# A change to a kernel

A Trainium2 kernel in Tile. Each change is traced through the code before it is run; then its result is given, and at the end why.

## The inputs

From the reference program:

~~~python
D_MODEL = 2048
BATCH = 1
SEQ = 256
DEPTH = 2
CHUNK = 64
N_LEFT_CHUNKS = 8
BAND = (N_LEFT_CHUNKS + 1) * CHUNK
HEAD_DIM = 64
N_HEADS = D_MODEL // HEAD_DIM
D_FF = 4 * D_MODEL
N_A_LAYERS = DEPTH // 2
N_B_LAYERS = DEPTH - N_A_LAYERS
DECAY_LORA = 96
ICLR_LORA = 96
GATE_LORA = 256
REL_CLIP = 256
RMS_EPS = 1e-6
GN_EPS = 64e-5
kernel_name = "rwkv7_yoco_chunk_band_attn_adaln"
_drawn_inputs = setup_inputs
def setup_inputs(seed: int = 0) -> dict:
    key = jax.random.key(seed)
    ks = iter(jax.random.split(key, 64))
    D = D_MODEL
    nrm = lambda shape, s: jax.random.normal(next(ks), shape, jnp.float32) * s
    nA, nB, L = N_A_LAYERS, N_B_LAYERS, DEPTH
    return {
        "x": nrm((BATCH, SEQ, D), 1.0),
        "c": nrm((BATCH, D), 1.0),
        "w_ada": nrm((L, D, 6 * D), 0.5 * D ** -0.5),
        "b_ada": nrm((L, 6 * D), 0.01),
        "g_mix": 1.0 + nrm((L, D), 0.02),
        "g_mlp": 1.0 + nrm((L, D), 0.02),
        "w_up": nrm((L, D, D_FF), D ** -0.5),
        "w_down": nrm((L, D_FF, D), D_FF ** -0.5),
        "rwkv_mu": jax.random.uniform(next(ks), (nA, 6, D), jnp.float32),
        "rwkv_w_r": nrm((nA, D, D), D ** -0.5),
        "rwkv_w_k": nrm((nA, D, D), D ** -0.5),
        "rwkv_w_v": nrm((nA, D, D), D ** -0.5),
        "rwkv_w_o": nrm((nA, D, D), D ** -0.5),
        "rwkv_w0": -1.0 + nrm((nA, D), 0.5),
        "rwkv_w1": nrm((nA, D, DECAY_LORA), D ** -0.5),
        "rwkv_w2": nrm((nA, DECAY_LORA, D), 0.5 * DECAY_LORA ** -0.5),
        "rwkv_a0": nrm((nA, D), 0.5),
        "rwkv_a1": nrm((nA, D, ICLR_LORA), D ** -0.5),
        "rwkv_a2": nrm((nA, ICLR_LORA, D), 0.5 * ICLR_LORA ** -0.5),
        "rwkv_g1": nrm((nA, D, GATE_LORA), D ** -0.5),
        "rwkv_g2": nrm((nA, GATE_LORA, D), GATE_LORA ** -0.5),
        "rwkv_k_k": 0.85 + nrm((nA, D), 0.05),
        "rwkv_k_a": 1.0 + nrm((nA, D), 0.05),
        "rwkv_r_k": nrm((nA, N_HEADS, HEAD_DIM), 0.1),
        "rwkv_ln_w": 1.0 + nrm((nA, D), 0.02),
        "rwkv_ln_b": nrm((nA, D), 0.01),
        "attn_w_q": nrm((nB, D, D), D ** -0.5),
        "attn_w_o": nrm((nB, D, D), D ** -0.5),
        "attn_rel_bias": nrm((nB, N_HEADS, 2 * REL_CLIP + 1), 0.5),
        "w_ada_kv": nrm((D, 2 * D), 0.5 * D ** -0.5),
        "b_ada_kv": nrm((2 * D,), 0.01),
        "g_kv": 1.0 + nrm((D,), 0.02),
        "w_k_shared": nrm((D, D), D ** -0.5),
        "w_v_shared": nrm((D, D), D ** -0.5),
        "g_final": 1.0 + nrm((D,), 0.02),
    }
def setup_inputs(seed=0):
    import zlib
    import numpy as np
    out = dict(_drawn_inputs(seed))
    spreads = {}
    factors = {'g_mix': 5.607,
     'g_mlp': 8.757,
     'rwkv_k_k': 152.824,
     'rwkv_ln_w': 180.298,
     'rwkv_ln_b': 200.0,
     'b_ada_kv': 8.0,
     'g_kv': 53.864,
     'g_final': 24.487,
     'attn_rel_bias': 17.066}
    for name, (base, spread) in spreads.items():
        noise = np.random.default_rng([zlib.crc32(name.encode()), seed]).standard_normal(out[name].shape)
        drawn = base * np.exp(spread * noise) if base else spread * noise
        out[name] = __import__('jax').numpy.asarray(drawn.astype(out[name].dtype))
    for name, factor in factors.items():
        out[name] = (out[name] * factor).astype(out[name].dtype)
    return out
~~~

## The kernel

This version passes the check below. Parts that the changes do not touch are left out, as marked.

~~~python
import math
from collections import deque
from contextlib import ExitStack, contextmanager, nullcontext
import numpy as np
import concourse.bacc as _bacc
import concourse.bass as bass
import concourse.tile as tile
from concourse import mybir
from concourse.bass_utils import run_bass_kernel_spmd
F32 = mybir.dt.float32
F32R = mybir.dt.float32r
AF = mybir.ActivationFunctionType
ALU = mybir.AluOpType
AX = mybir.AxisListType
P = 128
D = 2048
T = 256
KT = D // P
DFF = 8192
NQ = DFF // D
NPAIR = D // P
C = 64
H = C // 2
RMS_EPS = 1e-6
GN_EPS = 64e-5
TE = T + 2
HK = 8
RAW = 8
VECS = ["g_mix0", "g_mix1", "g_mlp0", "g_mlp1", "g_kv", "g_final",
        "mu0", "mu1", "mu2", "mu3", "mu4", "mu5",
        "w0", "a0", "k_k", "k_a", "r_k", "ln_w", "ln_b"]
VI = {n: i for i, n in enumerate(VECS)}
def _constants():
    i = np.arange(C)
    parts, at = [], {}
    def put(name, a):
        a = np.asarray(a, np.float32)
        if a.shape[0] == C:
            a = np.concatenate([a, a], 0)
        at[name] = (sum(p.shape[1] for p in parts), a.shape[1])
        parts.append(a)
    put("cols", np.tile(np.array([RMS_EPS, GN_EPS, -0.5, 1.0, 1 / 32], np.float32), (P, 1)))
# ... lines 43 to 47 left out
    for l in range(5):
# ... lines 49 to 51 left out
        put(f"lev{l}", np.tile(-m.T[:H, :H].astype(np.float32), (2, 1)))
    at["levs"] = (at["lev1"][0], 4 * H)
    put("eye", np.eye(C))
    put("eye_h", np.tile(np.eye(H), (2, 1)))
# ... lines 56 to 59 left out
    put("reset", np.tile((np.arange(T) % C != 0).astype(np.float32), (P, 1)))
    return np.concatenate(parts, 1), at
CST, CST_AT = _constants()
QS = [slice(H * i, H * i + H) for i in range(4)]
C_RMS, C_GN, C_MHALF, C_ONE, C_32ND = range(5)
class Pair:
    EARLY, INVERT, LATE = 8, 12, 16
    STEPS = EARLY + INVERT + LATE
    def steps(self):
        yield from self.early()
        yield from self.invert()
        yield from self.late()
    def __init__(self, body, j, v, tw, ta, tg, e01):
        self.b, self.j, self.v, self.tw, self.ta, self.tg, self.e01 = body, j, v, tw, ta, tg, e01
        self.heads, self.done = (slice(0, C), slice(C, P)), False
    def s(self, name="s", bufs=8):
        return self.b.pw.tile([P, T], F32, tag=name, bufs=bufs, name=name)
    def big(self, name, bufs):
        return self.b.pw.tile([P, 4, P], F32, tag=name, bufs=bufs, name=name)
    @staticmethod
    def ch(t):
        return t.rearrange("p (c t) -> p c t", t=C)
    def each(self, o, lhsT, rhs):
        for c in range(4):
            for K in self.heads:
                self.b.nc.tensor.matmul(o(c)[K], lhsT(c)[K], rhs(c)[K], start=True, stop=True)
    def tiles(self, o, lhsT, rhs, pairs):
        for c in range(4):
            for R, K in pairs:
                self.b.nc.tensor.matmul(o[QS[K], c, :], lhsT[QS[R], c, :], rhs[QS[R], c, :], start=True, stop=True,
                                        tile_position=(H * R, H * K))
    def head_sums(self, ps, hl):
        for i in range(2):
            self.b.nc.tensor.matmul(ps, self.b.bones, hl[:, i, :], start=i == 0, stop=i == 1)
    def parts(self, src, t=None, func=AF.Copy, scale=1.0):
        nc = self.b.nc
        hl = self.b.pw.tile([P, 2, T], F32R, tag="sq", bufs=1, name="sq")
        nc.scalar.activation(hl[:, 0, :], src, func, scale=scale)
        if t is None:
            t = self.s()
            nc.scalar.activation(t, src, func, scale=scale)
        nc.vector.tensor_tensor(out=hl[:, 1, :], in0=t, in1=hl[:, 0, :], op=ALU.subtract)
        return hl
    def early(self):
        b, nc, j, k, r, v, s, ch = self.b, self.b.nc, self.j, self.k, self.r, self.v, self.s, self.ch
        pw, vec, cst, e01 = b.pw, b.vec, b.cst, self.e01
        lw = self.lw
# ... lines 107 to 110 left out
        for o, at, b0 in ((sw, 0, "w0"), (a, T, "a0")):
# ... lines 112 to 129 left out
        self.pc = pw.tile([P, 4, 1], F32, tag="pc", bufs=4, name="pc")
# ... lines 131 to 157 left out
        self.vp = pw.tile([P, 4, C], F32, tag="vp", bufs=4, name="vp")
# ... lines 159 to 166 left out
    def corner(self, l):
        t = self.b.psm() if l == 5 else self.b.pp.tile([P, 512], F32, tag="iv", bufs=1, name="iv")
        return t.rearrange("p (c t) -> p c t", t=H)[:, 0:4, :]
    def invert(self):
        b, nc, s, ch, kr, bh, kh = self.b, self.b.nc, self.s, self.ch, self.kr, self.bh, self.kh
        cst, pp = b.cst, b.pp
        def every(name):
            return cst(name).unsqueeze(1).to_broadcast([P, 4, H])
        def half(name, bufs):
            return b.pw.tile([P, 4, H], F32, tag=name, bufs=bufs, name=name)
# ... lines 177 to 182 left out
        pg = pp.tile([P, 4, P], F32, tag="gr", bufs=1, name="gr")
# ... lines 184 to 194 left out
        als = b.pw.tile([P, 4, 4, H], F32, tag="al", bufs=2, name="al")
# ... lines 196 to 202 left out
        bk = self.bk = b.pw.tile([P, 2, 4, C], F32, tag="bk", bufs=3, name="bk")
# ... lines 204 to 207 left out
        for l in range(1, 6):
# ... lines 209 to 229 left out
            if l == 2:
                pg = pp.tile([P, 4, P], F32, tag="gr", bufs=1, name="gr")
# ... lines 232 to 235 left out
    def late(self):
        b, nc, j, s, ch, v = self.b, self.b.nc, self.j, self.s, self.ch, self.v
        kr, ar, mk, bk, vp, u, pc, heads = self.kr, self.ar, self.mk, self.bk, self.vp, self.u, self.pc, self.heads
        pw, pp, mm = b.pw, b.pp, nc.tensor.matmul
        bank = pp.tile([P, 2, T], F32, tag="lt", bufs=2, name="lt")
        pch, py = bank[:, 0, 0:3 * C].rearrange("p (a t) -> p a t", a=3), bank[:, 1, :]
        zs = None
        for c in range(4):
            if c == 3:
                lg = pw.tile([P, 2, P], F32, tag="lg", bufs=1, name="lg")
                nc.sync.dma_start(out=lg, in_=b.d["lora2"][j, :, 2:4])
            g, sa = (pw.tile([P, C], F32, tag=n_, bufs=3, name=n_) for n_ in ("g", "sa"))
# ... lines 248 to 265 left out
            if c < 3:
                with b.tc.issue_after(ins.ins):
                    for K in heads:
                        mm(pch[K, 2, :], bk[K, 0, c, :], sa[K, :], start=True, stop=False)
                    for K in heads:
                        mm(pch[K, 2, :], bk[K, 1, c, :], vp[K, c, :], start=False, stop=True)
                zn = pw.tile([P, C], F32, tag="zs", bufs=4, name="zs")
# ... lines 273 to 295 left out
class Body:
    RAW_BUFS = 6
    W_BUFS = 3
    SLOTS = 8
    def __init__(self, ctx, tc, d):
        self.tc, self.nc, self.d, self.ctx = tc, tc.nc, d, ctx
    def cst(self, name, rows=slice(None)):
        o, n = CST_AT[name]
        return self.csts[rows, o:o + n]
    def col(self, i, rows=slice(None)):
        o, _ = CST_AT["cols"]
        return self.csts[rows, o + i:o + i + 1]
    def vec(self, name, kt=None):
        i = VI[name]
        return self.vecs[:, i, :] if kt is None else self.vecs[:, i, kt:kt + 1]
    @contextmanager
    def ada_room(self, n):
        with self.tc.tile_pool(name=f"ada_{len(self.ada_done)}", bufs=1, reuse_waits="tile") as pool:
            self.ada_pool = pool, n
            yield
            self.ada_drain(n)
            self.ada_pool = None
    def raw(self, src, shape=None, ada=False):
        if ada and self.ada_pool:
            pool, n = self.ada_pool
            t = pool.tile([P, HK * P], F32, tag="rada", bufs=n, name="rada")
        else:
            t = self.wp.tile([P, HK * P], F32, tag="raw", bufs=self.RAW_BUFS, name="raw")
        if shape is not None:
            t = t.rearrange("p (a b) -> p a b", a=shape)
        self.nc.sync.dma_start(out=t, in_=src)
        return t
    def halves(self, raw, lo=0):
        nc = self.nc
        H = self.wp.tile([P, HK, P], F32R, tag="wH", bufs=self.W_BUFS, name="wH")
        L = self.wp.tile([P, HK, P], F32R, tag="wL", bufs=self.W_BUFS, name="wL")
        Hf, Lf = (t.rearrange("p a b -> p (a b)")[:, lo:] for t in (H, L))
        raw = raw[:, lo:]
        nc.scalar.copy(Hf, raw)
        self.nhalf += 1
        eng = nc.gpsimd if self.pool_every and self.nhalf % self.pool_every == 0 else nc.vector
        eng.tensor_tensor(out=Lf, in0=raw, in1=Hf, op=ALU.subtract)
        return H, L
    def weight_part(self, src, lo, hi):
        half, at = lo // HK * HK * P, lo % HK * P
        t = self.wp.tile([P, HK * P], F32, tag="raw", bufs=self.RAW_BUFS, name="raw")
        n = at if hi == KT else 0
        self.nc.sync.dma_start(out=t[:, n:], in_=src[:, half + n:half + HK * P])
        return [self.halves(t, n)] * (KT // HK)
    def weight(self, src):
        return [self.halves(self.raw(src[:, i * HK * P:(i + 1) * HK * P])) for i in range(KT // HK)]
    def proj(self, ps, w, a, kts=(0, KT), first=True, last=True):
        nc = self.nc
        for kt in range(*kts):
            H, L = w[kt // HK]
            i = kt % HK
            nc.tensor.matmul(ps, H[:, i, :], a(kt)[:, 0, :], start=(first and kt == 0), stop=False)
            nc.tensor.matmul(ps, H[:, i, :], a(kt)[:, 1, :], start=False, stop=False)
            ins = nc.tensor.matmul(ps, L[:, i, :], a(kt)[:, 0, :], start=False, stop=(last and kt == KT - 1))
        return ins.ins
    def proj2(self, ps, w, a, kts=(0, KT)):
        nc = self.nc
        for kt in range(*kts):
            H, L = w[kt // HK]
            i = kt % HK
            nc.tensor.matmul(ps, H[:, i, :], a(kt), start=(kt == 0), stop=False)
            ins = nc.tensor.matmul(ps[:, 0, :], L[:, i, :], a(kt)[:, 0, :], start=False, stop=(kt == KT - 1))
        return ins.ins
    def new_hl(self):
        return self.hp.tile([P, KT, 2, TE], F32R, tag="aHL", bufs=2, name="aHL")
    def ada_src(self, layer, part):
        if layer == "kv":
            at, w = 2 * 96 + 16 * part, self.d["w_ada_kv"]
        else:
            at, w = 96 * layer + 16 * part, self.d["w_ada"][layer]
        return w[:, part * D:(part + 1) * D], self.bada[:, at:at + KT]
    def ada_tiles(self):
        for key in [(0, 2), (0, 4), (0, 3), (0, 5), ("kv", 1), ("kv", 0),
                    (1, 1), (1, 0), (1, 2), (1, 4), (1, 3), (1, 5)]:
            for half in range(KT // HK):
                for kt in range(KT):
                    yield key, half, kt
    def ada_load(self):
        tile_ = next(self.adas, None)
        if tile_ is not None:
            key, half, kt = tile_
            w, n_ = self.ada_src(*key)[0], HK * P
            raw = self.raw(w[kt * P:(kt + 1) * P, half * n_:(half + 1) * n_], ada=True)
            self.ada_q.append((key, half, kt, raw))
        return tile_ is not None
    def ada_step(self):
        nc = self.nc
        if not (self.ada_q or self.ada_load()):
            return
        key, half, kt, raw = self.ada_q.popleft()
        ck = self.ct[:, kt:kt + 1]
        if kt == 0:
            self.fin(HK)
            self.acc = self.wp.tile([P, HK * P], F32, tag="acc", bufs=1, name="acc")
            nc.vector.tensor_scalar(out=self.acc, in0=raw, scalar1=ck, scalar2=0.0, op0=ALU.mult, op1=ALU.add)
        else:
            nc.vector.scalar_tensor_tensor(out=self.acc, in0=raw, scalar=ck, in1=self.acc, op0=ALU.mult, op1=ALU.add)
        if kt == KT - 1:
            self.fins = self.ada_sum(self.acc, self.mods[key], half, self.ada_src(*key)[1])
            if not self.lazy:
                self.fin(HK)
            if half == KT // HK - 1:
                self.ada_done.add(key)
    def ada_fill(self):
        while self.ada_pool and len(self.ada_q) < self.ada_pool[1] - 1 and self.ada_load():
            pass
    def ada_drain(self, n):
        for _ in range(min(n, len(self.ada_q))):
            self.ada_step()
    def ada_sum(self, acc, dst, half, bias):
        nc = self.nc
        ps = self.psm()[:, :HK]
        for n in range(HK):
            for g in range(0, P, 32):
                nc.tensor.matmul(ps[g:g + 32, n:n + 1], acc[:, n * P + g:n * P + g + 32], self.col(C_ONE),
                                 start=True, stop=True, tile_position=(0, g))
            if n == HK - 1:
                o = slice(half * HK, (half + 1) * HK)
                nc.vector.tensor_tensor(out=dst[:, o], in0=ps, in1=bias[:, o], op=ALU.add)
            yield
    def fin(self, n):
        for _ in range(n):
            next(self.fins, None)
    def ada(self, n=1):
        for _ in range(n):
            self.ada_step()
        self.ada_fill()
    def last_pe(self):
        pe = self.nc.tensor.engine
        return next(i for i in reversed(self.nc.cur_bb.bb.instructions) if i.engine == pe)
    def ada_need(self, *keys):
        while not all(k in self.ada_done for k in keys):
            self.ada_step()
        self.fin(HK)
    def gain(self, g, key):
        t = self.gp.tile([P, KT], F32, name=f"gain_{g}")
        self.nc.vector.scalar_tensor_tensor(out=t, in0=self.mods[key], scalar=1.0, in1=self.vec(g),
                                            op0=ALU.add, op1=ALU.mult)
        return t
    def ss_reset(self):
        self.ss = self.np.tile([P, T], F32, tag="ss", bufs=1, name="ss")
    def ss_add(self, x, n, eng=None):
        nc = self.nc
        if n == 0:
            nc.scalar.activation(self.ss, x, AF.Square)
        else:
            sq = self.np.tile([P, T], F32, tag="sq", bufs=2, name="sq")
            nc.scalar.activation(sq, x, AF.Square)
            (eng or nc.gpsimd).tensor_tensor(out=self.ss, in0=self.ss, in1=sq, op=ALU.add)
    def rstd(self, ps=None):
        nc = self.nc
        if ps is None:
            ps = self.psm()[:, :T]
            nc.tensor.matmul(ps, self.cst("ones"), self.ss, start=True, stop=True)
        v = self.np.tile([P, T], F32, tag="rv", bufs=1, name="rv")
        nc.vector.tensor_scalar(out=v, in0=ps, scalar1=1.0 / D, scalar2=RMS_EPS, op0=ALU.mult, op1=ALU.add)
        y = self.np.tile([P, T], F32, tag="rstd", bufs=1, name="rstd")
        nc.scalar.activation(y, v, AF.Ln)
        nc.scalar.activation(y, y, AF.Exp, scale=-0.5)
        u = self.np.tile([P, T], F32, tag="ru", bufs=1, name="ru")
        nc.vector.scalar_tensor_tensor(out=u, in0=y, scalar=-0.5, in1=y, op0=ALU.mult, op1=ALU.mult)
        nc.vector.tensor_tensor(out=u, in0=u, in1=v, op=ALU.mult)
        nc.vector.scalar_tensor_tensor(out=y, in0=u, scalar=1.5, in1=y, op0=ALU.add, op1=ALU.mult)
        return y
    def normed_tile(self, hl, n, x, rstd, gain, shift):
        nc = self.nc
        H, L = hl[:, n, 0, 0:T], hl[:, n, 1, 0:T]
        u = self.np.tile([P, T], F32, tag="un", bufs=3, name="un")
        nc.vector.scalar_tensor_tensor(out=u, in0=x, scalar=gain[:, n:n + 1], in1=rstd, op0=ALU.mult, op1=ALU.mult)
        nc.scalar.activation(H, u, AF.Identity, bias=shift[:, n:n + 1])
        nc.vector.scalar_tensor_tensor(out=L, in0=u, scalar=shift[:, n:n + 1], in1=H, op0=ALU.add, op1=ALU.subtract)
    def scaled(self, hl, n, gain):
        nc, x = self.nc, self.x[:, n, :]
        H, L = hl[:, n, 0, 0:T], hl[:, n, 1, 0:T]
        g = gain[:, n:n + 1]
        nc.scalar.activation(H, x, AF.Copy, scale=g)
        nc.vector.scalar_tensor_tensor(out=L, in0=x, scalar=g, in1=H, op0=ALU.mult, op1=ALU.subtract)
    def new_scaled(self, sh):
        nc = self.nc
        hl = self.new_hl()
        H, L = hl[:, :, 0, T:TE], hl[:, :, 1, T:TE]
        s = sh.unsqueeze(2).to_broadcast([P, KT, TE - T])
        nc.scalar.copy(H, s)
        nc.vector.tensor_tensor(out=L, in0=s, in1=H, op=ALU.subtract)
        return hl
    def late_norm(self, out, ps, rstd, op, scalar2):
        nc = self.nc
        nc.vector.tensor_tensor(out=out, in0=ps[:, 0:T], in1=rstd, op=ALU.mult)
        nc.vector.tensor_scalar(out=out, in0=out, scalar1=ps[:, T:T + 1], scalar2=scalar2, op0=ALU.add, op1=op)
    def split(self, hl, n, src, eng=None):
        nc = self.nc
        H, L = hl[:, n, 0, 0:T], hl[:, n, 1, 0:T]
        nc.scalar.copy(H, src)
        (eng or nc.vector).tensor_tensor(out=L, in0=src, in1=H, op=ALU.subtract)
    def run(self):
        nc, tc, d = self.nc, self.tc, self.d
        ctx = self.ctx
        gp = self.gp = ctx.enter_context(tc.tile_pool(name="gp", bufs=1))
        self.wp = ctx.enter_context(tc.tile_pool(name="wp", bufs=2))
        nc.scalar.preload_act_table_set("natural_log_exp_and_others")
        self.hp = ctx.enter_context(tc.tile_pool(name="hp", bufs=2))
        self.csts = gp.tile([P, CST.shape[1]], F32, name="csts")
        self.vecs = gp.tile([P, len(VECS), KT], F32, name="vecs")
        self.bada = gp.tile([P, 2 * 96 + 32], F32, name="bada")
        self.ct = gp.tile([P, KT], F32, name="ct")
        nc.scalar.dma_start(out=self.ct, in_=d["c"])
        self.mods = {}
        for layer in (0, 1, "kv"):
            for part in range(2 if layer == 0 else 0, 2 if layer == "kv" else 6):
                self.mods[(layer, part)] = gp.tile([P, KT], F32, name=f"mod_{layer}_{part}")
        self.mods01 = gp.tile([P, 2, KT], F32, name="mods01")
        for part in range(2):
            self.mods[(0, part)] = self.mods01[:, part, :]
        self.nhalf, self.pool_every = 0, 0
        self.lazy, self.fins, self.ada_pool = False, iter(()), None
        self.ada_done = set()
        self.adas, self.ada_q = self.ada_tiles(), deque()
        sv, sp = ExitStack(), ExitStack()
        v = self.layer_a(sv, sp)
        with ExitStack() as st:
            self.np = st.enter_context(tc.tile_pool(name="npl", bufs=1, side="right", reuse_waits="tile"))
            xp = st.enter_context(tc.tile_pool(name="xp", bufs=1, side="right", reuse_waits="tile"))
            self.x = xp.tile([P, KT, T], F32, name="x")
            for j in range(KT - 2, KT):
                self.split(self.y_hl, j, v[:, j, :])
            sv.close()
            self.ada_need((0, 2), (0, 4), (0, 3))
            nxt = self.out_proj(self.pp, "w_o", self.y_hl, (0, 2), "g_mlp0", (0, 4), (0, 3), self.o_ps)
            sp.close()
            with ExitStack() as s2:
                pp = s2.enter_context(tc.tile_pool(name="ps_m0", bufs=2, space=bass.MemoryType.PSUM, reuse_waits="tile"))
                self.psm = lambda: pp.tile([P, 512], F32, tag="m", bufs=2, name="m")
                s2.enter_context(self.ada_room(5))
                nxt = self.mlp(s2, pp, 0, *nxt, "g_kv", ("kv", 1), ("kv", 0))
            with ExitStack() as s2:
                pp = s2.enter_context(tc.tile_pool(name="ps_at", bufs=2, space=bass.MemoryType.PSUM, reuse_waits="tile"))
                self.psm = lambda: pp.tile([P, 512], F32, tag="m", bufs=1, name="m")
                s2.enter_context(self.ada_room(3))
                o_hl = self.attention(s2, pp, *nxt)
                self.ada_need((1, 2), (1, 4), (1, 3))
                nxt = self.out_proj(pp, "attn_w_o", o_hl, (1, 2), "g_mlp1", (1, 4), (1, 3))
            with ExitStack() as s2:
                pp = s2.enter_context(tc.tile_pool(name="ps_m1", bufs=2, space=bass.MemoryType.PSUM, reuse_waits="tile"))
                self.psm = lambda: pp.tile([P, 512], F32, tag="m", bufs=2, name="m")
                s2.enter_context(self.ada_room(5))
                self.mlp(s2, pp, 1, *nxt)
                r = self.rstd()
                for lo, hi, eng in ((0, 4, nc.vector), (11, 14, nc.gpsimd), (4, 8, nc.vector), (8, 11, nc.vector),
                                    (14, KT, nc.gpsimd)):
                    x = self.x[:, lo:hi, :]
                    eng.tensor_tensor(out=x, in0=x, in1=r.unsqueeze(1).to_broadcast([P, hi - lo, T]), op=ALU.mult)
                    (nc.sync if eng is nc.vector else nc.scalar).dma_start(out=d["out"][:, lo:hi, :], in_=x)
    def layer_a(self, st, sp):
        nc, tc, d = self.nc, self.tc, self.d
        pa = st.enter_context(tc.tile_pool(name="pa", bufs=1))
        v = pa.tile([P, KT, T], F32, name="v")
        tw = pa.tile([96, T], F32, name="tw")
        ta = pa.tile([96, T], F32, name="ta")
        tg = pa.tile([P, 2, T], F32, name="tg")
        with ExitStack() as s1:
            pp = s1.enter_context(tc.tile_pool(name="ps_a", bufs=2, space=bass.MemoryType.PSUM))
            self.psm = lambda: pp.tile([P, 512], F32, tag="m", bufs=1, name="m")
            s2 = s1.enter_context(ExitStack())
            ph = s2.enter_context(tc.tile_pool(name="ph", bufs=1))
            s3 = s2.enter_context(ExitStack())
            pb = self.np = s3.enter_context(tc.tile_pool(name="pb", bufs=1))
            h = ph.tile([P, KT, T + 1], F32, name="h")
# ... lines 568 to 575 left out
            crep = pb.tile([P, HK, 32], F32, name="crep")
            nc.vector.tensor_copy(crep, self.ct[:, :HK].unsqueeze(2).to_broadcast([P, HK, 32]))
            nc.vector.memset(h[:, :, 0:1], 0.0)
            gain = self.gp.tile([P, KT], F32, name="gain_g_mix0")
            sums = pb.tile([P, 2, KT], F32, name="sums01")
            rawa = lambda: pb.tile([P, HK * P], F32, tag="rawa", bufs=6, name="rawa")
            crow, diag = self.wp.tile([P, HK * P], F32, tag="acc", bufs=1, name="crow"), rawa()
# ... lines 583 to 585 left out
            for i in range(0, HK * P, 512):
                ps = pp.tile([P, 512], F32, tag="t", bufs=1, name="t")
# ... lines 588 to 590 left out
            def ada_blocks():
                lo = 0
                for w_ in blocks:
                    W, ks = w_ * P, HK // w_
                    ps = self.psm().rearrange("p (i n) -> p i n", i=2)
                    for part in (1, 0):
                        w = d["w_ada0"][:, part * D + lo * P:part * D + lo * P + W].rearrange("(a i p) n -> a p i n", p=P, i=ks)
                        for a in range(w_):
                            raw = rawa().rearrange("p (i n) -> p i n", i=ks)
                            nc.sync.dma_start(out=raw, in_=w[a])
                            for i in range(ks):
                                kt = ks * a + i
                                g = 32 * (kt % 4)
                                nc.tensor.matmul(ps[g:g + 32, part, :W], crep[:, kt, :], raw[:, i, :],
                                                 start=(part == 1 and kt < 4), stop=(part == 0 and kt >= HK - 4),
                                                 tile_position=(0, g))
                            yield
# ... lines 608 to 613 left out
                    t = pb.tile([P, 2 * T], F32, tag="adat", bufs=1, name="adat").rearrange("p (i n) -> p i n", i=2)
# ... lines 615 to 634 left out
            ss = pp.tile([P, 2, T], F32, tag="v3", bufs=1, name="v3")[:, 0, :]
            for n in range(KT):
                sq = pb.tile([P, T], F32, tag="sq", bufs=3, name="sq")
# ... lines 638 to 643 left out
            def diff(n):
                xx = ph.tile([P, T], F32, tag="xx", bufs=2, name="xx")
                nc.gpsimd.tensor_tensor(out=xx, in0=h[:, n, 0:T], in1=h[:, n, 1:T + 1], op=ALU.subtract)
                return xx
            def mixed(m, n, xx):
                t = ph.tile([P, T], F32, tag="mix", bufs=4, name="mix")
                nc.vector.scalar_tensor_tensor(out=t, in0=xx, scalar=self.vec(f"mu{m}", n),
                                               in1=h[:, n, 1:T + 1], op0=ALU.mult, op1=ALU.add)
                return t
            xv, xk = self.new_hl(), self.new_hl()
            pv = [pp.tile([P, 2, T], F32, tag=f"v{i}", bufs=1, name=f"v{i}") for i in range(4)]
            pl = [pp.tile([P, 2, T], F32, tag=f"l{i}", bufs=1, name=f"l{i}") for i in range(2)]
# ... lines 656 to 659 left out
            def v_part_weight():
                src = next(coming, None)
                return None if src is None else self.halves(self.raw(src))
            def v_part():
                lo, nk, i = next(parts)
                H, L = self.v_next
                nt = 8 // nk
                sums = [pp.tile([P, 2, T], F32, tag=t, bufs=1, name="t") for t in "tm"[:nt // 2]]
                for k in range(nt):
                    for kt in range(nk):
                        j, ps = nt * kt + k, sums[k // 2][:, k % 2, :]
                        a, b = (xv[:, lo + kt, i_, 0:T] for i_ in range(2))
                        last = k % 2 == 1 and kt == nk - 1
                        nc.tensor.matmul(ps, H[:, j, :], a, start=(k % 2 == 0 and kt == 0), stop=False)
                        nc.tensor.matmul(ps, H[:, j, :], b, start=False, stop=False)
                        nc.tensor.matmul(ps, L[:, j, :], a, start=False, stop=last)
# ... lines 676 to 679 left out
                    if lo == 0:
                        nc.scalar.copy(o, ps)
                    else:
                        nc.vector.tensor_tensor(out=o, in0=o, in1=ps, op=ALU.add)
            for n in range(KT):
                lw = pb.tile([P, 448], F32, tag="lw1", bufs=3, name="lw1")
                nc.sync.dma_start(out=lw, in_=d["lora1"][n // 4, :, n % 4, :])
                raw = self.raw(d["w_v_rows"][n])
                ahead = 5 if n + 2 < KT and ends[n + 1] == n + 2 else 0
                while adab_at < min(4 * KT, 4 * ends[min(n + 1, KT - 1)] + ahead):
                    next(adab)
                    adab_at += 1
                hn = h[:, n, 1:T + 1]
                nc.vector.scalar_tensor_tensor(out=hn, in0=hn, scalar=gain[:, n:n + 1], in1=r,
                                               op0=ALU.mult, op1=ALU.mult)
                nc.scalar.activation(hn, hn, AF.Identity, bias=self.mods[(0, 0)][:, n:n + 1])
                xx = diff(n)
                first, last = n == 0, n == KT - 1
                self.split(xv, n, mixed(3, n, xx))
                H, L = self.halves(raw)
                for i, m in enumerate((1, 4)):
                    nc.tensor.matmul(pl[0][:96, i, :], lw[:, i * 96:(i + 1) * 96], mixed(m, n, xx),
                                     start=first and i == 0, stop=last and i == 1)
                t = mixed(5, n, xx)
                for i in range(2):
                    nc.tensor.matmul(pl[1][:, i, :], lw[:, 192 + i * P:192 + (i + 1) * P], t,
                                     start=first and i == 0, stop=last and i == 1)
                for i in range(8):
                    ps = pv[i // 2][:, i % 2, :]
                    nc.tensor.matmul(ps, H[:, i, :], xv[:, n, 0, 0:T], start=first and i % 2 == 0, stop=False)
                    nc.tensor.matmul(ps, H[:, i, :], xv[:, n, 1, 0:T], start=False, stop=False)
                    nc.tensor.matmul(ps, L[:, i, :], xv[:, n, 0, 0:T], start=False, stop=last and i % 2 == 1)
                if n == 3:
                    self.v_next = v_part_weight()
                for _ in range((n >= 4) + (n >= KT - 2)):
                    v_part()
                self.split(xk, n, mixed(2, n, xx))
                nc.vector.scalar_tensor_tensor(out=hn, in0=xx, scalar=self.vec("mu0", n), in1=hn,
                                               op0=ALU.mult, op1=ALU.add)
            self.ada_done |= {(0, 0), (0, 1)}
            for _ in range(2):
                v_part()
            s3.close()
            weights = iter([d[n][j] for j in range(NPAIR) for n in ("w_k", "w_r")])
            self.wnext = self.weight(next(weights))
            for i in range(4):
                nc.scalar.copy(v[:, 2 * i:2 * i + 2, :], pv[i])
            nc.scalar.activation(tw, pl[0][:96, 0, :], AF.Tanh)
            nc.scalar.copy(ta, pl[0][:96, 1, :])
            ins = nc.scalar.activation(tg, pl[1], AF.Sigmoid)
            with tc.issue_after(ins.ins):
                nc.scalar.preload_act_table_set("natural_log_exp_and_others")
            xr = self.new_hl()
            for n in range(KT):
                self.split(xr, n, h[:, n, 1:T + 1])
            s2.close()
        with ExitStack() as s1:
            pw = self.pw = s1.enter_context(tc.tile_pool(name="pw", bufs=1, reuse_waits="tile"))
            pp = self.pp = sp.enter_context(tc.tile_pool(name="ps_b", bufs=1, space=bass.MemoryType.PSUM,
                                                         reuse_waits="tile"))
            self.psm = lambda: pp.tile([P, 512], F32, tag="ms", bufs=2, name="ms")
            self.bones = pw.tile([P, P], F32R, name="bones")
            nc.scalar.copy(self.bones, self.cst("bones"))
            e01 = [pw.tile([P, 4, C + 1], F32, name=f"e01_{i}") for i in range(2)]
            self.uf = [pw.tile([P, 4, C], F32, name=f"uf_{i}") for i in range(2)]
            for e, u in zip(e01, self.uf):
                nc.vector.memset(e[:, :, 0:1], 1.0)
                nc.gpsimd.memset(u, 0.0)
            pairs = [Pair(self, j, v[:, j, :], tw, ta, tg, e01[j % 2]) for j in range(NPAIR)]
            def proj_steps(pr):
                for dst, hl in (("k", xk), ("r", xr)):
                    w = self.wnext
                    src = next(weights, None)
                    self.wnext = None if src is None else self.weight(src)
                    ps = pp.tile([P, 2 * T], F32, tag="pj", bufs=2, name="pj")[:, :T]
                    for kt in range(KT):
                        self.proj(ps, w, lambda kt: hl[:, kt, :, 0:T], (kt, kt + 1))
                        if dst == "r" and kt == 1:
                            pr.lw = pw.tile([96, 2, P], F32, tag="lw", bufs=1, name="lw")
                            nc.sync.dma_start(out=pr.lw, in_=d["lora2"][pr.j, :96, 0:2])
                        if kt % 2 == 1:
                            if kt == KT - 1:
                                t = pw.tile([P, T], F32, tag=dst, bufs=2, name=dst)
                                nc.scalar.copy(t, ps)
                                setattr(pr, dst, t)
                            yield
            def out_steps():
                for n in range(8):
                    self.split(self.y_hl, n, v[:, n, :])
                sums, todo = self.o_ps, [(n, 0, HK) for n in range(8)] + [(n, HK, KT - 2) for n in range(4)]
                for n, lo, hi in todo:
                    if n % 2 == 0 and lo == 0:
                        tag = ("pj", "pj", "gr", "iv")[n // 2]
                        ps = pp.tile([P, 2 * T], F32, tag=tag, bufs=1 + (tag == "pj"), name="o")
                        sums.append(ps.rearrange("p (i t) -> p i t", i=2))
                    if lo == HK and n == 0:
                        assert all(p.done for p in pairs[:KT - 2])
                        for j in range(HK, KT - 2):
                            self.split(self.y_hl, j, v[:, j, :])
                    w = self.weight_part(d["w_o"][n], lo, hi)
                    for kt in range(lo, hi, 2):
                        self.proj(sums[n // 2][:, n % 2, :], w, lambda kt: self.y_hl[:, kt, :, 0:T],
                                  (kt, kt + 2), n % 2 == 0, False)
                        yield
            self.o_ps = []
            S, OUTS = self.SLOTS, 44
            inverts = range(Pair.EARLY, Pair.EARLY + Pair.INVERT)
            outs, done, n_out = None, 0, 0
            for slot in range(S * NPAIR + Pair.STEPS):
                live = []
                for j, pr in enumerate(pairs):
                    at = slot - S * (j + 1)
                    if 0 <= at < Pair.STEPS:
                        if at == 0:
                            pr.gen = pr.steps()
                        sums = at == Pair.STEPS - 3
                        live.append((0 if at in inverts else 1 + (at < Pair.EARLY) + 2 * sums, -at, pr))
                        pr.done = at == Pair.STEPS - 1
                last = self.last_pe()
                for _, _, pr in sorted(live, key=lambda x: x[:2]):
                    with tc.issue_after(last):
                        next(pr.gen)
                    last = self.last_pe()
                if slot < S * NPAIR:
                    if slot % S == 0:
                        dense = proj_steps(pairs[slot // S])
                    todo = 16 // S
                else:
                    if outs is None:
                        self.y_hl = self.new_hl()
                        outs = dense = out_steps()
                    todo = OUTS * (slot + 1 - S * NPAIR) // Pair.STEPS - n_out
                    n_out += todo
                with tc.issue_after(last):
                    for _ in range(todo):
                        next(dense, None)
                if slot >= 2 * S - 1:
                    if slot >= 2 * S and slot % 4 < 3:
                        self.ada_step()
                    if not self.ada_q:
                        self.ada_load()
            self.fin(HK)
        return v
    def out_proj(self, pp, wname, hl, gate, g, sc, sh, begun=()):
        nc, d = self.nc, self.d
        gain, nxt = self.gain(g, sc), None
        self.ss_reset()
        a = lambda kt: hl[:, kt, :, 0:T]
        for n0 in range(0, KT, 2):
            sums = []
            for n in (n0, n0 + 1):
                if begun:
                    nc.sync.dma_start(out=self.x[:, n, :], in_=d["x"][:, n, :])
                if n0 // 2 < len(begun):
                    ps = begun[n0 // 2][:, n - n0, :]
                    kt = KT - 2 if n < 4 else HK
                    self.proj(ps, self.weight_part(d[wname][n], kt, KT), a, (kt, KT), False, n > n0)
                    ps = [ps]
                else:
                    ps = pp.tile([P, 2, T], F32, tag="pj", bufs=2, name="pj")
                    self.proj2(ps, self.weight(d[wname][n]), a)
                    ps = [ps[:, 0, :], ps[:, 1, :]]
                sums.append(ps)
            for n, ps in zip((n0, n0 + 1), sums):
                x = self.x[:, n, :]
                for part in ps:
                    nc.vector.scalar_tensor_tensor(out=x, in0=part, scalar=self.mods[gate][:, n:n + 1], in1=x,
                                                   op0=ALU.mult, op1=ALU.add)
                if nxt is None:
                    nxt = self.new_scaled(self.mods[sh])
                self.scaled(nxt, n, gain)
                self.ss_add(x, n, nc.vector if n == KT - 1 else None)
                if n < KT - 6 and not begun:
                    self.ada()
                elif n >= KT - 6:
                    self.ada_drain(1)
        return nxt, gain, self.mods[sh]
    def sum2(self, t, ps):
        self.nc.scalar.copy(t, ps[:, 1, :])
        self.nc.vector.tensor_tensor(out=t, in0=ps[:, 0, :], in1=t, op=ALU.add)
    def mlp(self, st, pp, layer, scaled, gain, shift, g=None, sc=None, sh=None):
        nc, tc, d = self.nc, self.tc, self.d
        hp = st.enter_context(tc.tile_pool(name=f"hid{layer}", bufs=1, reuse_waits="tile"))
        rstd, hl, nxt = None, self.new_hl(), None
        self.ada_fill()
        def up(q, f):
            nonlocal rstd
            w = self.weight(d["w_up"][layer, q * KT + f])
            ps = pp.tile([P, 512], F32, tag="pj", bufs=3, name="pj")
            t = hp.tile([P, T], F32, tag="t", bufs=2, name="t")
            h = hp.tile([P, 2, T], F32R, tag="hHL", bufs=18, name="hHL")
            if q == 0 and f < RAW:
                ins = self.proj(ps[:, :TE], w, lambda kt: scaled[:, kt], (0, 12))
                if rstd is None:
                    with tc.issue_after(ins):
                        rstd = self.rstd()
                self.proj(ps[:, :TE], w, lambda kt: scaled[:, kt], (12, KT))
                self.late_norm(t, ps, rstd, ALU.max, 0.0)
            else:
                ps = ps.rearrange("p (i t) -> p i t", i=2)
                self.proj2(ps, w, lambda kt: hl[:, kt, :, 0:T])
                self.sum2(t, ps)
                nc.scalar.activation(t, t, AF.Relu)
            nc.scalar.activation(h[:, 0, :], t, AF.Square)
            nc.scalar.activation(t, t, AF.Square)
            nc.vector.tensor_tensor(out=h[:, 1, :], in0=t, in1=h[:, 0, :], op=ALU.subtract)
            hid.append(h)
            if q or f >= RAW - 2:
                self.ada_tick(layer)
        for q in range(NQ):
            hid = []
            for f in range(KT):
                up(q, f)
                if q == 0 and f < RAW:
                    for n in range(KT // RAW * f, KT // RAW * (f + 1)):
                        self.normed_tile(hl, n, self.x[:, n, :], rstd, gain, shift)
            if q == 0:
                self.ada_need((layer, 5))
            if q == NQ - 1:
                self.ss_reset()
                if g is not None:
                    self.ada_need(sc, sh)
                    next_gain = self.gain(g, sc)
            for n in range(KT):
                w = self.weight(d["w_down"][layer, q * KT + n])
                ps = pp.tile([P, 2, T], F32, tag="pj", bufs=3, name="pj")
                self.proj2(ps, w, lambda kt: hid[kt])
                x = self.x[:, n, :]
                for i in range(2):
                    nc.vector.scalar_tensor_tensor(out=x, in0=ps[:, i, :], scalar=self.mods[(layer, 5)][:, n:n + 1],
                                                   in1=x, op0=ALU.mult, op1=ALU.add)
                if q == NQ - 1:
                    if g is not None:
                        if nxt is None:
                            nxt = self.new_scaled(self.mods[sh])
                        self.scaled(nxt, n, next_gain)
                    self.ss_add(x, n, nc.vector if n == KT - 1 else None)
                    if g is None:
                        nc.scalar.activation(x, x, AF.Copy, scale=self.vec("g_final", n))
                if q == NQ - 1 and n >= KT - 9:
                    self.ada_drain(1)
                else:
                    self.ada_tick(layer)
        return nxt and (nxt, next_gain, self.mods[sh])
    def ada_tick(self, layer):
        self.nticks = getattr(self, "nticks", 0) + 10
        self.ada(self.nticks // 20 + 1)
        self.nticks %= 20
    def attention(self, st, pp, scaled, kv_gain, kv_shift):
        nc, tc, d = self.nc, self.tc, self.d
        pk = st.enter_context(tc.tile_pool(name="pat", bufs=1, reuse_waits="tile"))
        ks = pk.tile([P, KT, T], F32, name="ks")
        vt = pk.tile([P, KT, 2, P], F32, name="vt")
        rstd, hkv = None, self.new_hl()
        self.ada_fill()
        def projected(src, hl, dst, ada, between=()):
            between = iter(between)
            w = self.weight(src)
            ps = pp.tile([P, 2, T], F32, tag="pj", bufs=2, name="pj")
            for q in range(0, KT, 4):
                ins = self.proj2(ps, w, lambda kt: hl[:, kt, :, 0:T], (q, q + 4))
                with tc.issue_after(ins):
                    next(between, lambda: None)()
            self.sum2(dst, ps)
            self.ada(ada)
        for j in range(RAW):
            ps = pp.tile([P, 512], F32, tag="pj", bufs=2, name="pj")
            w = self.weight(d["w_k_shared"][j])
            ins = self.proj(ps[:, :TE], w, lambda kt: scaled[:, kt], (0, 12))
            if rstd is None:
                with tc.issue_after(ins):
                    rstd = self.rstd()
            self.proj(ps[:, :TE], w, lambda kt: scaled[:, kt], (12, KT))
# ... lines 953 to 961 left out
        def token_major(j, t):
            pt = self.psm().rearrange("p (a b) -> p a b", b=P)
            for tt in range(2):
                nc.tensor.transpose(pt[:, tt, :], t[:, tt * P:(tt + 1) * P], self.cst("ident"))
            nc.scalar.copy(vt[:, j, :, :], pt[:, 0:2, :])
        none = lambda: None
        turn = none
        for j in range(KT):
            t = pk.tile([P, T], F32, tag="q", bufs=3, name="vf")
# ... lines 971 to 974 left out
        def scores(j, q):
            out = []
            for hd in range(2):
                K = slice(C * hd, C * hd + C)
                s = pk.tile([P, 384], F32, tag="s", bufs=5, name="s")
# ... lines 980 to 982 left out
                S = pp.tile([P, 512], F32, tag="S", bufs=2, name="S")
# ... lines 984 to 987 left out
                m = pk.tile([P, 4], F32, tag="mx", bufs=4, name="mx")
# ... lines 989 to 998 left out
        def weighted(j, probs):
            po = pp.tile([P, T], F32, tag="po", bufs=1, name="po")
            sTs = []
            for s in probs:
                pT = pp.tile([P, 512], F32, tag="pT", bufs=2, name="pT")
                for i in range(3):
                    nc.tensor.transpose(pT[:, i * P:(i + 1) * P], s[:, i * P:(i + 1) * P], self.cst("ident"))
                sT = pk.tile([P, 384], F32, tag="sT", bufs=2, name="sT")
# ... lines 1007 to 1009 left out
            for hd, sT in enumerate(sTs):
                K = slice(C * hd, C * hd + C)
# ... lines 1012 to 1016 left out
        for j in range(KT + 2):
            last = weighted(j - 2, probs.pop(j - 2)) if j >= 2 else iter(())
            def score():
                if 0 < j <= KT:
                    probs[j - 1] = scores(j - 1, qs.pop(j - 1))
            step = lambda: next(last, None)
            if j < KT:
                qs[j] = pk.tile([P, T], F32, tag="q", bufs=3, name="q")
# ... lines 1025 to 1029 left out
def _cols(a):
    return np.ascontiguousarray(np.asarray(a).reshape(-1, KT, P).transpose(2, 0, 1))
def _pack(w):
    w = np.asarray(w)
    kb, nb = w.shape[0] // D, w.shape[1] // P
    w = w.reshape(kb, KT, P, nb, P).transpose(0, 3, 2, 1, 4)
    return np.ascontiguousarray(w).reshape(kb * nb, P, D)
# ... lines 1037 to 1083 left out
def build(arrays):
    nc = _bacc.Bacc("TRN2", target_bir_lowering=False, num_devices=1)
    d = {n: nc.dram_tensor(n, a.shape, F32, kind="ExternalInput").ap() for n, a in arrays.items()}
    d["out"] = nc.dram_tensor("out", (P, KT, T), F32, kind="ExternalOutput").ap()
    with tile.TileContext(nc) as tc, ExitStack() as ctx:
        Body(ctx, tc, d).run()
    if not nc.is_finalized():
        nc.finalize()
    return nc
def kernel(**inputs):
    arrays = _arrange(**inputs)
    nc = build(arrays)
    r = run_bass_kernel_spmd(nc, [arrays], core_ids=[0])
    out = np.asarray(r.results[0]["out"])
    return out.transpose(1, 0, 2).reshape(D, T).T[None].copy()
~~~

## The check

Each version is built for the chip and then run in the instruction-level simulator with its race detector on. The run must end, and the outputs must be finite and agree with the reference within bounds. A version can fail by a data race, a semaphore race, a deadlock, NaN or inf, wrong values, a read of memory that it has not written, or a refusal by the build. The simulator fills memory that was never written with NaN and refuses most reads of bytes that still belong to an earlier tile. Tile gives a tile its slot at its first write; tiles of one tag take their slots in the order in which the code first writes them, while other ready work may be reordered; a deadlock over slots is found when the kernel is built.

## Change 1, to the kernel above

~~~diff
--- before.py
+++ after.py
@@ -426,7 +426,9 @@
             self.ada_step()
         self.ada_fill()
     def last_pe(self):
-        pe = self.nc.tensor.engine
+        return self.last_on(self.nc.tensor)
+    def last_on(self, engine):
+        pe = engine.engine
         return next(i for i in reversed(self.nc.cur_bb.bb.instructions) if i.engine == pe)
     def ada_need(self, *keys):
         while not all(k in self.ada_done for k in keys):
@@ -814,8 +816,9 @@
                     for _ in range(todo):
                         next(dense, None)
                 if slot >= 2 * S - 1:
-                    if slot >= 2 * S and slot % 4 < 3:
-                        self.ada_step()
+                    with tc.issue_after(self.last_on(nc.vector)):
+                        if slot >= 2 * S and slot % 4 < 3:
+                            self.ada_step()
                     if not self.ada_q:
                         self.ada_load()
             self.fin(HK)
~~~

### Trace

1. Hunk 1 turns `last_pe` into a call of a new `last_on(engine)`, which scans `self.nc.cur_bb.bb.instructions` backwards for the last instruction whose `.engine` equals `engine.engine`. No buffer, bank, tag or semaphore is touched. Hunk 2 wraps `if slot >= 2 * S and slot % 4 < 3: self.ada_step()` in `with tc.issue_after(self.last_on(nc.vector)):`. The `ada_load` call stays outside. Touched: ordering edges on the Vector queue around the `acc` and `raw` reads and the `dst[:, o]` write.

2. Is `last_pe` unchanged? Before: `pe = self.nc.tensor.engine`, then `next(i for i in reversed(...) if i.engine == pe)`. After: `last_on(self.nc.tensor)` sets `pe = engine.engine`, the same value. The existing uses, `with tc.issue_after(last): next(pr.gen)`, see the same instruction objects.

3. Is `nc.vector.engine` a valid attribute, and does the scan find something? `nc.tensor.engine` is read in the passing code, and `nc.vector` is an engine object of the same kind. The loop body starts with slot 0; the new block is first entered at slot 15 (`2 * S - 1` = 15 with S = 8). By then `halves` has traced many `eng.tensor_tensor` with `pool_every = 0`, so `eng` is `nc.vector`. Memsets `nc.vector.memset(e[:, :, 0:1], 1.0)` also precede. `StopIteration` would need a basic block without any Vector instruction; there is no runtime loop or If in the printed lines, so the block does not change. Closed.

4. Argument type: elsewhere `tc.issue_after(ins.ins)` takes the raw instruction, and `last_pe()` returns an element of the same list. `last_on(nc.vector)` returns the same kind. An `ada_step` block that traces instructions on other engines: the edge applies only to those on `ins`'s engine, Vector here. Matmuls do not arise in `ada_step` itself except through `fin`.

5. Hand run. Slot 15: `slot >= 16` is false, so the block traces nothing; then `ada_q` is empty and `ada_load` queues tile (0,2), half 0, kt 0. Slot 16: 16 % 4 = 0, `ada_step` pops it; kt == 0, so `self.fin(HK)` walks `iter(())`, `acc` is allocated and `tensor_scalar` reads `raw` and `ct`. That Vector op gets an edge from the last traced Vector op. Slots 17 and 18 step too; slot 19 (19 % 4 = 3) skips. With the queue empty after each step, each pops one and loads one. An empty block is legal on its face: slot 15 and each slot with remainder 3 have no instruction, and `with tc.issue_after(last)` around `for _ in range(todo): next(dense, None)` can already be empty of TensorE work when `todo` is 0 or the generator is spent.

6. Step at kt == 15 of a half: `scalar_tensor_tensor`, then `self.fins = self.ada_sum(...)` creates a generator, and `if not self.lazy: self.fin(HK)` runs it, `lazy` being False. It traces `ps = self.psm()[:, :HK]` (tag `ms`, bufs=2), 32 matmuls, and one Vector `tensor_tensor` into `dst[:, o]`. The final `tensor_tensor` gets an edge to the earlier Vector op; the matmuls get none. Generator resumption occurs within the `with`, so nothing leaks outside.

7. Can the edges form a cycle? Every edge goes from an instruction traced earlier to one traced later on the same engine. Data dependencies also go from earlier to later. The remaining danger is slots: a tile waiting for a slot released by something that is now ordered after it. Candidate: predecessor V (last Vector op of the slot's trace) belongs to a pair step or to `halves` of a weight. Does V need a slot freed by the `ada_step` instructions?

8. `acc` has bufs=1: the new `acc` at kt 0 needs the old one released, whose last readers, for every `acc` after the first, are the matmuls of `ada_sum`, traced earlier. `raw` with 6 bufs: `ada_load`'s DMA fills one and its only reader is the next `ada_step`. While it is held, `weight` allocates from the other five in code order. Suppose V is the `wL` subtract for a raw later than the ada raw. V needs its raw slot; with 6 slots, raws in trace order after the ada raw until its step: slot 15 loads at its end, slot 16 traces `next(dense)` twice, of which the first, the projection's start, calls `self.weight(src)`: 2 raws. A slot has at most two yields, and a weight comes once per 8 yields, so at most 2 raws. For the out phase, todo is 44*(n)/36, at most 2 per slot, and `weight_part` takes one raw each at the start of an item of 4 or 3 yields: at most one. Slot 19 skips, so the tile loaded at 18 spans slots 19 and 20; with one weight per four slots, still 2 raws, plus the ada raw is 3 of 6. No starvation.

9. `wH`/`wL` with bufs 3 each: V's L tile waits for earlier weights' matmuls. The next weight is prefetched (`wnext`), so 2 held plus 2 requested from 3 slots; V may therefore wait until earlier dense matmuls read the first half. Do those matmuls depend on the current `ada_step`? They are traced in `proj_steps`, up to 8 yields, partly AFTER this `ada_step`. Follow: slot 16: `w` = wnext (halves A0, A1), new weight B0, B1. B0 takes slot 3, B1 needs A0's release, after kt 7, traced at yield 4, slot 17. So V = subtract of B1 at slot 16 can wait for matmuls traced at slot 17, and `ada_step` of slot 16 waits for V.

10. Does anything slot 17 needs for those matmuls depend on slot 16's `ada_step`? The dense matmuls need A0, `xk`, and bank `pj`. But pair steps at slot 17 precede them by `issue_after(last)` on TensorE: their matmuls need Vector ops of pair steps, which carry no edge to the ada ops, unless through `ms`: `psm()` tiles are first written in trace order. At a kt 15 step, `ada_sum` writes an `ms` tile at its matmuls, which need `acc` complete, which now needs V. A pair step at the next slot wanting `ms` comes after it in tag order, and its matmuls precede, by the TensorE edge, the dense matmuls that release A0. The chain would be V → acc → ada matmuls → `ms` of next slot → next slot's dense kt 7 → release of A0 → V: a cycle, when a kt 15 step falls in a slot where a weight starts.

11. Does it occur? Weights start at slots 16, 20, 24... (8 yields per dst, two per slot). Steps run at remainders 0, 1, 2, three per four slots: step index i = 3m for slot 16+4m. The kt 15 steps are i = 15, 31, 47, ...; 15 = 3*5, so m = 5, slot 36: a weight-start slot. Is V there B1's subtract? The dense block is traced last; the last Vector op is that of B1's `halves`, since `proj` adds TensorE only. The release of A0 needs kt 7, fourth yield, traced at slot 37.

12. Slot 37, pairs live: at = 37 - 8(j+1): j=3 gives 5, j=2 gives 13, j=1 gives 21, j=0 gives 29. Which use `ms` there sits in left-out lines; at 13 is inside `invert`, whose level chain uses `iv` and `psm` at l == 5. A `corner` or head-sum matmul with `ms` is plausible, not shown. Later coincidences: i = 63 (m=21, slot 100), i = 111 (slot 164 is past the dense phase); slot 100 has the same residues, 100 % 8 = 4.

13. Check of the release count: A1 from slot 32's weight. At slot 36 start, the `r` weight (A0, A1) was made at slot 32 and the older pair released by slot 35. Three `wH` slots: A0, A1, B0; B1 waits on A0. Step 9 stands. Yet A0 is only released by kt 7 matmuls, traced at slot 37's second half. Steps kt 0..3 fall in slot 36 (two yields of 2 kts), kt 4..7 in slot 37: confirmed. Even without `ms` in slot 37, is another path present? TensorE itself runs its queue in issue order; the ada matmuls are traced before slot 37's matmuls, though the scheduler may place the latter first if ready, since no edge binds them. `with tc.issue_after(last)` at slot 37 starts from `last = self.last_pe()`: the last TensorE instruction traced, which at slot 37 is the final matmul of `ada_sum` from slot 36. So slot 37's first pair step's matmuls have an edge from the ada matmuls, with no `ms` use needed.

14. Chain in full: B1's subtract (V) → slot 36's final `acc` update by the new edge → `ada_sum` matmuls reading `acc` → slot 37's pair or dense matmuls by `issue_after(last)` → dense kt 7, last reader of A0 → slot for B1's `wH` and `wL` → V. Dense alone carries it: if a pair step issues no matmul, `last` stays the ada matmul and binds the dense block directly.

15. Remaining: operand legality and space are unchanged; values are unchanged. The finding is a closed wait over slots at slot 36, on printed lines, independent of the schedule. The forecast is a deadlock found at the build.

Verdict before the run: it deadlocks (chance of passing: 6 in 100).

### Result

The version deadlocked.

~~~text
DeadlockException: Deadlock detected!
Tile lg_4346 (needed by I-4347, InstDMACopy from kernel.py::246) is waiting for a slot of tag 'lg' (without tag= or offset=, a tile's tag is its name) of pool 'pw' (bufs=1); all of that tag's slots are held by lg_3788.
Tile lw_4306 (needed by I-4307, InstDMACopy from kernel.py::761) is waiting for a slot of tag 'lw' (without tag= or offset=, a tile's tag is its name) of pool 'pw' (bufs=1); all of that tag's slots are held by lw_3714.
Tile wH_3703 (needed by I-3705, InstTensorCopy from kernel.py::334) is waiting for a slot of tag 'wH' (without tag= or offset=, a tile's tag is its name) of pool 'wp' (bufs=3); all of that tag's slots are held by wH_3423, wH_3429, wH_3697.
Tile raw_4007 (needed by I-4008, InstDMACopy from kernel.py::326) is waiting for a slot of tag 'raw' (without tag= or offset=, a tile's tag is its name) of pool 'wp' (bufs=6); all of that tag's slots are held by raw_3591, raw_3701, raw_3757, raw_3824, raw_3884, raw_4001.
Tile acc_3822 (needed by I-3823, InstTensorScalarPtr from kernel.py::395) is waiting for a slot of tag 'acc' (without tag= or offset=, a tile's tag is its name) of pool 'wp' (bufs=1); all of that tag's slots are held by acc_2545.
If the tiles on a line above must be live at the same time, raise bufs= for their tag or give some of them another tag.
  line 1098, in kernel: nc = build(arrays)
  line 1091, in build: with tile.TileContext(nc) as tc, ExitStack() as ctx:
~~~

## Trying a fix

Steps 9 to 14 found this: `wH_3703` is B1, `wH_3423` and `wH_3429` the current halves A0 and A1, `wH_3697` is B0; `acc_2545` is the unfinished accumulator behind which `acc_3822` queues. The repair needs a Vector predecessor traced before `dense` requests halves: the slot's last pair-step instruction.

~~~diff
--- before.py
+++ after.py
@@ -803,4 +803,5 @@
                         next(pr.gen)
                     last = self.last_pe()
+                behind = self.last_on(nc.vector)
                 if slot < S * NPAIR:
                     if slot % S == 0:
@@ -817,5 +818,5 @@
                         next(dense, None)
                 if slot >= 2 * S - 1:
-                    with tc.issue_after(self.last_on(nc.vector)):
+                    with tc.issue_after(behind):
                         if slot >= 2 * S and slot % 4 < 3:
                             self.ada_step()
~~~

`behind` is taken after the pair steps and before the dense block, so the subtract of B1 no longer precedes the `acc` update, and A0 can be released in the next slot. The edge stays on Vector, with no tile or byte added. The remaining risk is a pair Vector instruction that itself waits for a `pw` slot released by a later-traced step, in left-out lines; the printed buffer counts make that unlikely. Chance of passing: 80 in 100.

The patched version passed the check.

The run confirms that the ring over slots is gone; it does not single out which slots held it, and the patched version was not run on a chip. The patch cures the fault for the check. It gives up the order of `ada_step` behind the same slot's `halves`. That `behind` is a pair-step instruction, and the forecast's "unlikely", rest on left-out lines. A fourth `W_BUFS` slot is another place, at a cost in SBUF, untested.

## Why change 1 failed

The deciding rule is in the code: the source of the new edge waits for a slot that only work queued behind that edge frees. The wait comes from `W_BUFS = 3` and the prefetch into `wnext`. Before the change the same slots were awaited, but no Vector edge bound the `acc` update to the prefetch's subtract, so `ada_sum` could run and let the next slot's matmuls through.

On a chip. The build stops while the instructions are being ordered, so no program exists and nothing reaches a chip.

The trace in hindsight. The forecast was right, by the real cause. Steps 11, 13 and 14 decided it.

Step 5: "can already be empty of TensorE work when `todo` is 0 or the generator is spent" is false. `todo` is 2 in the projection phase and 1 or 2 afterwards; `out_steps` has 8*4 + 4*3 = 44 yields for `OUTS` = 44, and a projection 16 for 16.

Step 13: "since no edge binds them" is false; the `issue_after(last)` edge binds slot 37's matmuls, as the same step then says.

Step 12's `ms` use in pair steps rested on left-out lines and was not needed. Step 10 names `ms` as the only tie from the pair steps' Vector work to the ada work. For a slot that follows a kt 15 step that is false: the `issue_after(last)` edge of step 13 ties them without `ms`, and the messages name no wait for `ms`.

To carry over. When an ordering edge starts at "the last instruction traced" on an engine, find which instruction that is in each slot. Check whether it waits for a pool slot that only work queued behind the edge will release.
